# A change to a kernel

A Trainium2 kernel in Tile. Each change is traced through the code before it is run; then its result is given, and at the end why.

## The inputs

From the reference program:

~~~python
D_MODEL = 1024
BATCH = 1
SEQ = 256
DEPTH = 1
DEC_BATCH = 1
DEC_SEQ = 1024
PAST_LEN = 128
MIX_WIDTH = D_MODEL
MLA_WIDTH = MIX_WIDTH // 2
NA_WIDTH = MIX_WIDTH - MLA_WIDTH
MLA_HEADS = 8
MLA_V_DIM = MLA_WIDTH // MLA_HEADS
MLA_NOPE_DIM = 64
MLA_ROPE_DIM = 32
MLA_QK_DIM = MLA_NOPE_DIM + MLA_ROPE_DIM
Q_LORA_RANK = 384
KV_LORA_RANK = 256
ROPE_THETA = 10000.0
Q_BLOCK = 128
NA_HEADS = 8
NA_HEAD_DIM = NA_WIDTH // NA_HEADS
GRID_W = 64
NA_KH = 8
NA_KW = 16
IN_COLS = Q_LORA_RANK + KV_LORA_RANK + MLA_ROPE_DIM + 3 * NA_WIDTH
D_FF = int(math.ceil(8 * D_MODEL / 3 / 256)) * 256
EPS = 1e-6
NEG_INF = -1e30
kernel_name = "hymba_mla_natten_encoder"
_drawn_inputs = setup_inputs
def setup_inputs(seed: int = 0) -> dict:
    key = jax.random.key(seed)
    ks = jax.random.split(key, 20)
    f32 = jnp.float32
    def w(k, shape, fan_in):
        return jax.random.normal(k, shape, f32) * (fan_in ** -0.5)
    def gain(k, shape):
        return 1.0 + 0.05 * jax.random.normal(k, shape, f32)
    L = DEPTH
    return {
        "x_prompt": jax.random.normal(ks[0], (BATCH, SEQ, D_MODEL), f32),
        "x_sample": jax.random.normal(ks[1], (DEC_BATCH, DEC_SEQ, D_MODEL), f32),
        "attn_norm_g": gain(ks[2], (L, D_MODEL)),
        "w_in": w(ks[3], (L, D_MODEL, IN_COLS), D_MODEL),
        "q_norm_g": gain(ks[4], (L, Q_LORA_RANK)),
        "kv_norm_g": gain(ks[5], (L, KV_LORA_RANK)),
        "w_uq": w(ks[6], (L, Q_LORA_RANK, MLA_HEADS * MLA_QK_DIM), Q_LORA_RANK),
        "w_ukv": w(ks[7], (L, KV_LORA_RANK, MLA_HEADS * (MLA_NOPE_DIM + MLA_V_DIM)), KV_LORA_RANK),
        "na_rpb": 0.1 * jax.random.normal(ks[8], (L, NA_HEADS, 2 * NA_KH - 1, 2 * NA_KW - 1), f32),
        "mla_out_g": gain(ks[9], (L, MLA_WIDTH)),
        "na_out_g": gain(ks[10], (L, NA_WIDTH)),
        "w_o": w(ks[11], (L, MIX_WIDTH, D_MODEL), MIX_WIDTH),
        "ffn_norm_g": gain(ks[12], (L, D_MODEL)),
        "w_gate": w(ks[13], (L, D_MODEL, D_FF), D_MODEL),
        "w_up": w(ks[14], (L, D_MODEL, D_FF), D_MODEL),
        "w_down": w(ks[15], (L, D_FF, D_MODEL), D_FF),
        "final_norm_g": gain(ks[16], (D_MODEL,)),
    }
def setup_inputs(seed=0):
    import zlib
    import numpy as np
    out = dict(_drawn_inputs(seed))
    spreads = {}
    factors = {}
    for name, (base, spread) in spreads.items():
        noise = np.random.default_rng([zlib.crc32(name.encode()), seed]).standard_normal(out[name].shape)
        drawn = base * np.exp(spread * noise) if base else spread * noise
        out[name] = __import__('jax').numpy.asarray(drawn.astype(out[name].dtype))
    for name, factor in factors.items():
        out[name] = (out[name] * factor).astype(out[name].dtype)
    return out
~~~

## The kernel

This version passes the check below. Parts that the changes do not touch are left out, as marked.

~~~python
import math
from contextlib import ExitStack
import numpy as np
import concourse.bass as bass
import concourse.tile as tile
from concourse import mybir
from concourse.masks import make_identity
from concourse._compat import with_exitstack
F32 = mybir.dt.float32
F32R = mybir.dt.float32r
AF = mybir.ActivationFunctionType
ALU = mybir.AluOpType
AX = mybir.AxisListType
PSUM = bass.MemoryType.PSUM
P = 128
D = 1024
NTOK_P, NTOK_S = 256, 1024
NTOK = NTOK_P + NTOK_S
NT = NTOK // P
KC = D // P
QR, KVR, RD = 384, 256, 32
CW = QR + KVR + RD
HEADS = 8
PAIRS = HEADS // 2
DH = 64
DFF = 2816
NF = DFF // P
# ... lines 28 to 33 left out
def encoder_trunk(ctx: ExitStack, tc: tile.TileContext, x_tm, x_T, g_attn, w_c, w_v, w_qk,
# ... lines 35 to 45 left out
    xm_d = [tc.dram_tile([P, D], F32, name=f"xm_d{t}") for t in range(NT)]
    def pool(name, bufs=1, side=None, space=None):
        kw = {"reuse_waits": "tile"}
        if side:
            kw["side"] = side
        if space:
            kw["space"] = space
        return tc.alloc_tile_pool(name=name, bufs=bufs, **kw)
    def load(out, in_):
        nc.sync.dma_start(out=out, in_=in_)
# ... lines 56 to 66 left out
    make_identity(nc, ident)
    ones = const.tile([P, P], F32, name="ones")
    nc.vector.memset(ones, 1.0)
    mhalf = const.tile([P, 2], F32, name="mhalf")
    nc.vector.memset(mhalf, -0.5)
    def rstd_of(out, ss, n):
        w = out.shape[1]
        nc.gpsimd.tensor_scalar(out=out, in0=ss, scalar1=1.0 / n, scalar2=EPS,
                                op0=ALU.mult, op1=ALU.add)
        nc.gpsimd.tensor_tensor(out=out, in0=out, in1=mhalf[:, 0:w], op=ALU.pow)
    def split_w(hi, lo, raw):
        nc.gpsimd.tensor_scalar(out=hi, in0=raw, scalar1=1.0, scalar2=1.0, op0=ALU.mult,
                                op1=ALU.mult)
        nc.gpsimd.tensor_tensor(out=lo, in0=raw, in1=hi, op=ALU.subtract)
    def split_ps(hi, lo, ps):
        i = nc.scalar.copy(out=hi, in_=ps)
        nc.vector.tensor_sub(out=lo, in0=ps, in1=hi)
        return i.ins
    def split_ps_scaled(hi, lo, ps, s):
        nc.scalar.activation(hi, ps, AF.Copy, scale=s)
        nc.vector.scalar_tensor_tensor(out=lo, in0=ps, scalar=s, in1=hi,
                                       op0=ALU.mult, op1=ALU.subtract)
    def mm3(out, sh, sl, mh, ml, first, last):
        nc.tensor.matmul(out, lhsT=sh, rhs=mh, start=first, stop=False)
        nc.tensor.matmul(out, lhsT=sh, rhs=ml, start=False, stop=False)
        nc.tensor.matmul(out, lhsT=sl, rhs=mh, start=False, stop=last)
    p1 = pool("p1")
    hT_h = p1.tile([P, KC, NTOK], F32R, name="hT_h")
    hT_l = p1.tile([P, KC, NTOK], F32R, name="hT_l")
    rb = pool("rb", side="right")
    ra = pool("ra", side="right")
    rx = pool("rx")
    pa = pool("pa", space=PSUM)
    px = pool("px", space=PSUM, side="right")
    ga = p1.tile([P, KC], F32, name="ga")
    gq_b = ra.tile([P, QR + KVR], F32, name="gq_b")
    ck = ra.tile([P, NT, RD], F32, name="ck")
    sk = ra.tile([P, NT, RD], F32, name="sk")
    wr = ra.tile([P, 2, 3, 256], F32R, name="wr")
    wc, step = [], {}
    HOLD = {(0, 768): (7, 2), (1, 0): (8, 2), (1, 256): (9, 0), (1, 768): (9, 1)}
    NU = 3
    def split_g(h, l, raw, kc):
        nc.scalar.activation(h, raw, AF.Copy, scale=ga[:, kc:kc + 1])
        nc.vector.scalar_tensor_tensor(out=l, in0=raw, scalar=ga[:, kc:kc + 1], in1=h,
                                       op0=ALU.mult, op1=ALU.subtract)
    def load_wc(kc):
        nm = ("wqk_raw", "wqk_h", "wqk_l", "wqk_h", "wqk_l")
        raw = (rb.tile([P, KC, P], F32, name=nm[kc], bufs=1 if kc == 0 else 2)
               .rearrange("p a b -> p (a b)")[:, 0:CW] if kc < 5 else
               rx.tile([P, CW], F32, name="wc_raw", bufs=2))
        load(raw, w_c[kc])
        h = ra.tile([P, CW], F32R, name=f"wc_h{kc}")
        l = ra.tile([P, CW], F32R, name=f"wc_l{kc}")
        split_g(h, l, raw, kc)
        wc.append((h, l))
    def split_x(t, xT, q=None):
        ks = slice(0, KC) if q is None else slice(4 * q, 4 * q + 4)
        sl = (slice(None), ks, slice(t * P, (t + 1) * P))
        nc.scalar.copy(out=hT_h[sl], in_=xT[:, ks])
        nc.vector.tensor_sub(out=hT_l[sl], in0=xT[:, ks], in1=hT_h[sl])
    def load_half(t, xT, q):
        load(xT[:, 4 * q:4 * q + 4], x_T[t, :, 4 * q:4 * q + 4])
    def rms_x(t):
        x = rx.tile([P, D], F32, name="x", bufs=2)
        load(x, x_tm[t * P:(t + 1) * P, :])
# ... lines 133 to 137 left out
    def scale_x(t, xT, r):
        rm = ra.tile([P, P], F32, name="r_m", bufs=1)
        nc.gpsimd.tensor_scalar(out=rm, in0=ones, scalar1=r, scalar2=1.0, op0=ALU.mult,
                                op1=ALU.mult)
# ... lines 142 to 145 left out
    def norm_tile(t):
        xT = (rb.tile([P, KC, P], F32, name="wqk_h", bufs=2) if t in (3, 4) else
              rx.tile([P, KC, P], F32, name="xT", bufs=3))
        load(xT, x_T[t])
        scale_x(t, xT, rms_x(t))
    def latents(t, r0=None):
        ts_ = slice(t * P, (t + 1) * P)
        pq = pa.tile([P, QR], F32, name="lat", bufs=4)
        pk = pa.tile([P, QR], F32, name="lat", bufs=4)[:, 0:KVR + RD]
        for kc in range(KC):
            wh, wl = wc[kc]
            f, e = kc == 0, kc == KC - 1
            mm3(pq, hT_h[:, kc, ts_], hT_l[:, kc, ts_], wh[:, 0:QR], wl[:, 0:QR], f, e)
            mm3(pk, hT_h[:, kc, ts_], hT_l[:, kc, ts_], wh[:, QR:], wl[:, QR:], f, e)
# ... lines 160 to 165 left out
        if r0 is None:
            nc.scalar.copy(out=c[:, 0:QR], in_=pq)
            nc.vector.tensor_copy(out=c[:, QR:], in_=pk)
        else:
            nc.scalar.activation(c[:, 0:QR], pq, AF.Copy, scale=r0)
            nc.vector.tensor_scalar(out=c[:, QR:], in0=pk, scalar1=r0, scalar2=1.0,
                                    op0=ALU.mult, op1=ALU.mult)
        nc.gpsimd.tensor_tensor(out=t2[:, 0:16], in0=kr[:, 16:32], in1=sk[:, t, 0:16], op=ALU.mult)
        nc.gpsimd.tensor_tensor(out=t2[:, 16:32], in0=kr[:, 0:16], in1=sk[:, t, 16:32], op=ALU.mult)
        nc.gpsimd.tensor_tensor(out=kr, in0=kr, in1=ck[:, t], op=ALU.mult)
        nc.scalar.activation(junk, c[:, 0:QR], AF.Square, accum_out=ss[:, 0:1])
        nc.scalar.activation(junk[:, 0:KVR], c[:, QR:QR + KVR], AF.Square, accum_out=ss[:, 1:2])
        nc.gpsimd.tensor_scalar(out=r[:, 0:1], in0=ss[:, 0:1], scalar1=1.0 / QR, scalar2=EPS,
                                op0=ALU.mult, op1=ALU.add)
        nc.gpsimd.tensor_scalar(out=r[:, 1:2], in0=ss[:, 1:2], scalar1=1.0 / KVR, scalar2=EPS,
                                op0=ALU.mult, op1=ALU.add)
        nc.gpsimd.tensor_tensor(out=r, in0=r, in1=mhalf, op=ALU.pow)
        nc.vector.scalar_tensor_tensor(out=c[:, 0:QR], in0=c[:, 0:QR], scalar=r[:, 0:1],
                                       in1=gq_b[:, 0:QR], op0=ALU.mult, op1=ALU.mult)
        nc.vector.scalar_tensor_tensor(out=c[:, QR:QR + KVR], in0=c[:, QR:QR + KVR],
                                       scalar=r[:, 1:2], in1=gq_b[:, QR:],
                                       op0=ALU.mult, op1=ALU.mult)
        nc.gpsimd.tensor_tensor(out=kr, in0=kr, in1=t2, op=ALU.add)
        stg = ra.tile([P, 2, 6, P], F32R, name="stg", bufs=2)
        tq = pa.tile([P, 4, P], F32, name="trc")
        for i in range(4):
            step[t, 0] = nc.tensor.transpose(tq[:, i], c[:, i * P:(i + 1) * P], ident).ins
# ... lines 193 to 195 left out
        step[t, 1] = nc.tensor.transpose(tk[0:RD, 1], c[:, 5 * P:5 * P + RD], ident).ins
# ... lines 197 to 202 left out
    def load_wr():
        for c in range(3):
            raw = rx.tile([P, CW], F32, name="wc_raw", bufs=2)[:, 0:256]
            load(raw, w_qr[:, c])
            split_w(wr[:, 0, c], wr[:, 1, c], raw)
    def rope_q(t, stg):
        ts_ = slice(t * P, (t + 1) * P)
        bank = pa.tile([P, 512], F32, name="pr")
        pr = bank[:, 0:256]
        for c in range(3):
            mm3(pr, stg[:, 0, c], stg[:, 1, c], wr[:, 0, c], wr[:, 1, c], c == 0, c == 2)
# ... lines 214 to 223 left out
        nc.gpsimd.tensor_tensor(out=t1, in0=t1, in1=t2, op=ALU.add)
        tr = bank[:, 256:].rearrange("p (g t) -> p g t", g=2)
        for g in range(2):
            step[t, 2] = nc.tensor.transpose(tr[:, g], t1[:, 4 * g:4 * g + 4].rearrange("p h d -> p (h d)"), ident).ins
        sr = ra.tile([P, 2, 2, P], F32R, name="sr", bufs=2)
        split_ps_scaled(sr[:, 0], sr[:, 1], tr, QSCALE)
        for s in range(2):
            store_r(rope_d[:, s, :, ts_].rearrange("g p t -> p g t"), sr[:, s])
    xu = [rx.tile([P, KC, P], F32, name="xT", bufs=3) for _ in range(NU)]
    load_half(0, xu[0], 0)
    load(ga, g_attn)
    split_x(0, xu[0], 0)
    halves = [(t, q) for t in range(NU) for q in range(2)][1:]
    for kc in range(KC):
# ... lines 238 to 244 left out
    load(gq_b[:, 0:QR], g_q.partition_broadcast(P))
    load(gq_b[:, QR:], g_kv.partition_broadcast(P))
    load(ck, cos_k)
    load(sk, sin_k)
    load_wr()
    for t in range(NT):
        if NU < t + 3 < NT:
# ... lines 252 to 255 left out
        if t + 3 == NT:
# ... lines 257 to 263 left out
    def qk_weights(i):
        raw = rb.tile([P, KC, P], F32, name="wqk_raw")
        load(raw, w_qk[i])
        wh = rb.tile([P, KC, P], F32R, name="wqk_h", bufs=2)
        wl = rb.tile([P, KC, P], F32R, name="wqk_l", bufs=2)
        nc.gpsimd.tensor_tensor(out=raw, in0=raw, op=ALU.mult,
                                in1=ga.unsqueeze(2).to_broadcast([P, KC, P]))
        split_w(wh, wl, raw)
        wqk[i] = wh, wl
    def qk_ftile(i):
        wh, wl = wqk[i]
        dst = rq if (i // 2) % 2 == 0 else rc
        nm = "qk"[i % 2]
        ab = [dst.tile([P, NTOK], F32R, name=f"{nm}{x}") for x in "ab"]
        kl = dst.tile([P, NTOK], F32R, name="kl") if nm == "k" else None
        for c0, cn in CHUNKS:
            o = pj.tile([P, 512], F32, name="pj", bufs=2)[:, 0:cn]
            sl = slice(c0, c0 + cn)
            with ExitStack() as es:
                if (i, c0) in HOLD:
                    es.enter_context(tc.issue_after(step[HOLD[i, c0]]))
                for kc in range(KC):
                    mm3(o, wh[:, kc], wl[:, kc], hT_h[:, kc, sl], hT_l[:, kc, sl],
                        kc == 0, kc == KC - 1)
            for u in range(2):
                own, oth = slice(64 * u, 64 * u + 64), slice(64 - 64 * u, 128 - 64 * u)
                if nm == "q":
                    nc.scalar.activation(ab[u][own, sl], o[own], AF.Copy, scale=NSCALE)
                    nc.vector.scalar_tensor_tensor(out=ab[u][oth, sl], in0=o[own], scalar=NSCALE,
                                                   in1=ab[u][own, sl], op0=ALU.mult,
                                                   op1=ALU.subtract)
                else:
                    nc.scalar.copy(out=ab[u][own, sl], in_=o[own])
                    nc.scalar.copy(out=ab[u][oth, sl], in_=o[own])
                    nc.vector.tensor_sub(out=kl[own, sl], in0=o[own], in1=ab[u][own, sl])
# ... lines 299 to 305 left out
    V = rV.tile([P, NT, 512], F32, name="V")
    rv = pool("rv", side="right")
    wv = []
    for kc in range(KC):
        raw = rv.tile([P, 512], F32, name="wv_raw", bufs=6)
        load(raw, w_v[kc])
        h = rv.tile([P, 512], F32R, name=f"wv_h{kc}")
        l = rv.tile([P, 512], F32R, name=f"wv_l{kc}")
        split_g(h, l, raw, kc)
        wv.append((h, l))
    for t in range(NT):
        ts_ = slice(t * P, (t + 1) * P)
        pv = pb.tile([P, 512], F32, name="na_t", bufs=2)
        for kc in range(KC):
            mm3(pv, hT_h[:, kc, ts_], hT_l[:, kc, ts_], wv[kc][0], wv[kc][1],
                kc == 0, kc == KC - 1)
        nc.scalar.copy(out=V[:, t], in_=pv)
# ... lines 323 to 329 left out
    load(mi_s[:, 0], m_int)
    load(mi_s[:, 1], m_edge)
# ... lines 332 to 335 left out
    load(mp_s, m_prompt)
    def na_bias(p):
        g = rcm.tile([P, 16, 2, 24], F32, name="g_s")
        ls = PAIRS * 31 * 62
        for qr in range(16):
            off = rpb_s.offset + p * 31 * 62 + (15 - qr) * 62 + 7
            src = bass.AP(rpb_s.tensor, off, [[ls - 1, 8], [31, 32], [1, 24]])
            load(g[8 * qr:8 * qr + 8].rearrange("p r h j -> p (r h) j"), src)
        bs = rc.tile([P, 2, 2, 384], F32, name="b_s")
        for hh in range(2):
            gv = g[:, :, hh, :].rearrange("p r (g j) -> p g r j", j=8)
            for e in range(2):
                for gg in range(3):
                    nc.gpsimd.tensor_tensor(
# ... lines 350 to 352 left out
                        op=ALU.add)
# ... lines 354 to 356 left out
        for T in range(2):
            for qr in range(4):
                off = rpb_p.offset + p * 7 * 254 + (3 - qr) * 254 + 63 - 32 * T
                src = bass.AP(rpb_p.tensor, off, [[lp - 1, 32], [127, 8], [1, 64]])
                load(gp[32 * qr:32 * qr + 32, T].rearrange("p r h c -> p (r h) c"), src)
            for hh in range(2):
                for u in range(2):
                    us = slice(u * P, (u + 1) * P)
                    nc.gpsimd.tensor_tensor(
                        out=bp[:, T, hh, us].rearrange("p (r c) -> p r c", r=4),
                        in0=gp[:, T, :, hh, 32 * u:32 * u + 32],
                        in1=mp_s[:, T, us].rearrange("p (r c) -> p r c", r=4), op=ALU.add)
        return bs, bp
    def na_pair(p, bs, bp):
        (qa, qb, _), (ka, kb, kl) = qk[2 * p], qk[2 * p + 1]
        units = [("s", j) for j in range(8)] + [("p", j) for j in range(2)]
        for n_unit, (kind, j) in enumerate(units):
# ... lines 374 to 383 left out
            nm = rc.tile([P, 2], F32, name="na_m", bufs=3)
            o = pb.tile([P, 2, DH], F32, name="na_o", bufs=2)
            for hh in range(2):
                hs = slice(64 * hh, 64 * hh + 64)
                s = pb.tile([P, 384], F32, name="na_s", bufs=2)[:, 0:n]
                qs, ks = slice(qt * P, qt * P + P), slice(k0, k0 + n)
# ... lines 390 to 396 left out
                elif j == 0:
                    bias = bs[:, hh, 1, P:3 * P]
                elif j == 7:
# ... lines 400 to 403 left out
                nc.vector.tensor_tensor_reduce(out=sb, in0=s, in1=bias, scale=-1.0, scalar=3e38,
                                               op0=ALU.add, op1=ALU.min,
                                               accum_out=nm[:, hh:hh + 1])
                nc.scalar.activation(sb, sb, AF.Exp, scale=-1.0, bias=nm[:, hh:hh + 1],
# ... lines 408 to 412 left out
                if hh == 0:
                    nc.scalar.copy(out=pt, in_=tp)
# ... lines 415 to 417 left out
                for i, kt in enumerate(kts):
# ... lines 419 to 442 left out
    for nm in ("lc", "lw", "ke", "kp", "qp", "qA", "lv0", "qC", "p2"):
        rslot[nm] = pool(nm)
        lstack.append(rslot[nm])
    for nm in ("lv1", "ko", "rp", "qB"):
        rslot[nm] = pool(nm, side="right")
        lstack.append(rslot[nm])
    lc, lw, p2, rp = (rslot[nm] for nm in ("lc", "lw", "p2", "rp"))
# ... lines 450 to 456 left out
    def small_w(src, n):
        raw = lw.tile([P, 512], F32, name="w2_raw", bufs=2)
        rv_ = raw[:, 0:n * P].rearrange("p (a b) -> p a b", b=P)
        load(rv_, src)
# ... lines 461 to 464 left out
    for c in range(2):
        raw = lw.tile([P, 512], F32, name="w2_raw", bufs=2)
        load(raw, w_uv[c])
        wt = q_slot[0][c]
        split_w(wt[:, 0], wt[:, 1], raw)
        wv2.append(wt)
    cT = [[None] * 5 for _ in range(2)]
# ... lines 472 to 479 left out
    for t in range(NT):
        ts_ = slice(t * P, (t + 1) * P)
        pv = pv2.tile([P, 512], F32, name="pv2", bufs=2)
        for c in range(2):
            mm3(pv, cT[0][3 + c][:, ts_], cT[1][3 + c][:, ts_], wv2[c][:, 0], wv2[c][:, 1],
# ... lines 485 to 487 left out
        vt.append(v)
# ... lines 489 to 505 left out
    def put_q(x, i, ps):
        rs = slice(64 * i, 64 * i + 64)
        split_ps_scaled(x[rs, 0], x[rs, 1], ps[rs], QSCALE)
    def project_chunk(w, c0, nk, ch):
        ps = pv2.tile([P, 512], F32, name="pv2", bufs=2)
        a, n = CHUNKS[ch]
        for k in range(nk):
            mm3(ps[:, 0:n], w[:, 0, k], w[:, 1, k], cT[0][c0 + k][:, a:a + n],
                cT[1][c0 + k][:, a:a + n], k == 0, k == nk - 1)
        return ps
    def project_first():
# ... lines 517 to 524 left out
        for ch in range(3):
            ps = project_chunk(wk, 3, 2, ch)
            for i in range(2):
                rs = slice(64 * i, 64 * i + 64)
                x = K[i][0] if ch == 0 else K[i][1][:, :, 512 * (ch - 1):512 * ch]
                split_ps(x[rs, 0], x[rs, 1], ps[rs, 0:CHUNKS[ch][1]])
        for ch in (1, 0):
            ps = project_chunk(wq, 0, 3, ch)
            for i in range(2):
                put_q(Q[i][ch], i, ps[:, 0:CHUNKS[ch][1]])
# ... lines 535 to 538 left out
    cur = project_first()
# ... lines 540 to 544 left out
    def s_tile(which=None):
        i = s_count[0] % 2 if which is None else which
        s_count[0] = i + 1
        return (ppa, ppb)[i].tile([P, 1024], F32, name=f"S{i}")
    def project(w, c0, nk, parts=(0, 1, 2)):
# ... lines 550 to 553 left out
        for k in range(nk):
            for n, (i, m) in enumerate(((0, 0), (0, 1), (1, 0))):
                for o, a, w_ in outs:
                    nc.tensor.matmul(o, lhsT=w[:, i, k], rhs=cT[m][c0 + k][:, a:a + w_],
                                     start=k == 0 and n == 0, stop=k == nk - 1 and n == 2)
        return pP, pS
    def project_pair(p):
# ... lines 561 to 565 left out
        for i in range(2):
            rs = slice(64 * i, 64 * i + 64)
            for x, ps in zip(K[i], (pP, pS)):
                split_ps(x[rs, 0], x[rs, 1], ps[rs])
# ... lines 570 to 574 left out
    def project_rest(p, Q, wq):
        for i in range(2):
            Q[i].append(q_tile(p, i, 2))
        _, pS = project(wq, 0, 3, (2,))
        for i in range(2):
            put_q(Q[i][2], i, pS[:, 512:])
    def attend(p, Q, K, c_lo, c_hi, sample):
# ... lines 582 to 587 left out
        for c in range(c_lo, c_hi):
            at = p2.tile([P, 2, P], F32, name="at", bufs=2)
            for i in range(2):
# ... lines 591 to 593 left out
                l = p2.tile([P, 2], F32, name="ml", bufs=3)
                nm = p2.tile([P, 2], F32, name="mm", bufs=3)
                if sample:
                    pt = [[rp.tile([P, 4, 256], F32R, name="PT", bufs=6) for _ in range(ngrp)]
                          for _ in range(2)]
# ... lines 599 to 601 left out
                for u in range(2):
                    us = slice(u * P, (u + 1) * P)
                    qs = slice(q0 + u * P, q0 + (u + 1) * P)
                    S = s_tile()[:, 0:ntok]
                    for a in range(0, ntok, step):
                        mm3(S[:, a:a + step], q[:, 0, qs], q[:, 1, qs],
                            k[:, 0, a:a + step], k[:, 1, a:a + step], True, True)
                    nc.vector.reduce_max(out=nm[:, u:u + 1], in_=S, axis=AX.X, negate=True)
                    ex = p2.tile([P, 1024], F32, name="ex", bufs=2)[:, 0:ntok]
                    nc.scalar.activation(ex, S, AF.Exp, bias=nm[:, u:u + 1], scale=1.0,
# ... lines 612 to 627 left out
                nc.scalar.copy(out=os_, in_=oT)
                op = pp.tile([P, 512], F32, name="o", bufs=2)[:, 0:256]
                for u in range(2):
                    us = slice(u * P, (u + 1) * P)
                    nc.tensor.transpose(op[:, us], os_[:, us], ident)
                ob = p2.tile([P, 2, 2, DH], F32, name="ob", bufs=2)
                nc.scalar.copy(out=ob.rearrange("p u s d -> p (u s d)"), in_=op)
                r = p2.tile([P, 2], F32, name="mr", bufs=3)
                nc.vector.reciprocal(r, l)
                nc.gpsimd.tensor_tensor(out=ob[:, :, 0], in0=ob[:, :, 0], in1=ob[:, :, 1],
                                        op=ALU.add)
                nc.gpsimd.tensor_tensor(out=at[:, :, i * DH:(i + 1) * DH], in0=ob[:, :, 0],
                                        in1=r.unsqueeze(2).to_broadcast([P, 2, DH]),
                                        op=ALU.mult)
            row = base + c * 256
            store(a_d[row:row + 256, p * P:(p + 1) * P].rearrange("(u t) f -> t u f", u=2), at)
    for p in range(PAIRS):
        attend(p, cur[0], cur[1], 0, 1, True)
        if p == 0:
            project_rest(0, cur[0], cur[2])
        attend(p, cur[0], cur[1], 0, 1, False)
        nxt = project_pair(p + 1) if p + 1 < PAIRS else None
        attend(p, cur[0], cur[1], 1, 2, True)
        if nxt:
            project_rest(p + 1, nxt[0], nxt[2])
        attend(p, cur[0], cur[1], 2, 4, True)
        cur = nxt
    for x in reversed(lstack):
        x.release()
    ppb.release()
    pp.release()
    ppa.release()
    NQ = NTOK // 2
    NS = NQ // 2
    rS = pool("rS", side="right")
    rY = pool("rY", side="right")
    rA = pool("rA", side="right")
# ... lines 665 to 671 stand in the diff
    po = pool("po", space=PSUM)
    gm = rm.tile([P, KC], F32, name="gm")
    gf = rm.tile([P, KC], F32, name="gf")
    load(gm, g_mix)
    load(gf, g_ffn)
    wo = []
    for kc in range(KC):
        raw = rm.tile([P, D], F32, name="m", bufs=3)
        load(raw, w_o[kc])
        wt = rw.tile([P, 2, D], F32R, name=f"wo{kc}")
        nc.gpsimd.tensor_scalar(out=raw, in0=raw, scalar1=gm[:, kc:kc + 1], scalar2=1.0,
                                op0=ALU.mult, op1=ALU.mult)
        split_w(wt[:, 0], wt[:, 1], raw)
        wo.append(wt)
    def mix_in(t):
        ts_ = slice(t * P, (t + 1) * P)
        mx = rm.tile([P, D], F32, name="m", bufs=3)
        load(mx[:, 0:512], a_d[ts_, :])
        load(mx[:, 512:], b_d[ts_, :])
        x = rxm.tile([P, D], F32, name="x", bufs=2)
        load(x, x_tm[ts_, :])
        mn = rm.tile([P, D], F32, name="m", bufs=3)
        ss = rm.tile([P, 2], F32, name="ssm", bufs=2)
        r = rm.tile([P, 2], F32, name="rm", bufs=2)
        for i in range(2):
            hs = slice(i * 512, (i + 1) * 512)
            nc.scalar.activation(mn[:, hs], mx[:, hs], AF.Square, accum_out=ss[:, i:i + 1])
        rstd_of(r, ss, 512)
        for i in range(2):
            hs = slice(i * 512, (i + 1) * 512)
            nc.gpsimd.tensor_scalar(out=mn[:, hs], in0=mx[:, hs], scalar1=r[:, i:i + 1],
                                    scalar2=1.0, op0=ALU.mult, op1=ALU.mult)
        mT = rt.tile([P, 2, KC, P], F32R, name="mT", bufs=2)
        for q in range(2):
            tr = po.tile([P, 4, P], F32, name="trm", bufs=1)
            for i in range(4):
                kc = 4 * q + i
                nc.tensor.transpose(tr[:, i], mn[:, kc * P:(kc + 1) * P], ident)
            last_split[0] = split_ps(mT[:, 0, 4 * q:4 * q + 4], mT[:, 1, 4 * q:4 * q + 4], tr)
        return mT, x
    def out_proj(t, mT, x):
        for hf in range(2):
            hs = slice(hf * 512, (hf + 1) * 512)
            ps = po.tile([P, 512], F32, name="po", bufs=2)
            for kc in range(KC):
# ... lines 717 to 723 stand in the diff
        nc.scalar.activation(h2, x, AF.Square, accum_out=ss)
        store(xm_d[t], x)
        rstd_of(r, ss, D)
# ... lines 727 to 868 stand in the diff
        for n in AFTER.get(m, ()):
# ... lines 870 to 916 stand in the diff
    rC.release()
    rB.release()
    rA.release()
    rY.release()
    rS.release()
    pm[1].release()
    pm[0].release()
    NH = NF // 2
    NLAST = 5
    l5w, l5x, l5r = l5 = [pool("l5w"), pool("l5x"), pool("l5r")]
    r5a, r5b = r5 = [pool(nm, side="right") for nm in ("r5a", "r5b")]
    pd = pool("pd", space=PSUM)
    xs, wraw = {}, {}
    gl_b = r5a.tile([P, D], F32, name="gl_b")
    halves = r5a.tile([P, 5], F32, name="halves")
# ... lines 932 to 937 stand in the diff
            return
        dh = int(bs[0][1]) - 1
        if ("t", dh, f) not in wraw:
            pl = l5r if dh == 1 and f < NH - 1 else r5a
            wraw["t", dh, f] = pl.tile([P, 2, 512], F32, name=f"w{dh}_{f}")
        t = wraw["t", dh, f]
        ks = sorted(int(b[0]) - 1 for b in bs if int(b[1]) - 1 == dh)
        at = 2 * f + NF * dh
        load(t[:, ks[0]:ks[-1] + 1],
             w_down[at + ks[0]:at + ks[-1] + 1].rearrange("n p d -> p n d"))
        for k in ks:
            wraw[f"{k + 1}{dh + 1}", f] = t[:, k]
        load_w(m, f)
    araw = {}
    def load_a(m, f):
        araw[m, f] = r5b.tile([P, NQ], F32, name="as", bufs=4)
        load(araw[m, f], act_d[m][f])
    def act_operand(m, f):
        h = r5b.tile([P, 2, NQ], F32R, name="ah", bufs=5)
        split_f(h, araw.pop((m, f)))
        return h
    def w_operand(m, f):
        src = [wraw[b, f] for b in B_OP[m] if isinstance(b, str)]
        raw = src[0]
        if len(src) == 2:
            raw = r5b.tile([P, 512], F32, name="ws", bufs=2)
            nc.vector.tensor_tensor(out=raw, in0=src[0], in1=src[1], op=B_OP[m][1])
        w = l5w.tile([P, 2, 512], F32R, name="w", bufs=5)
        split_f(w, raw)
        return w
    def put(m, t, ps):
        for b, sign in D_OUT[m]:
            T, hf = int(b[0]) - 1, int(b[1]) - 1
            o = xs[5 * T + t][:, hf * 512:(hf + 1) * 512]
            if sign == 1:
                nc.vector.tensor_add(out=o, in0=ps, in1=o)
            else:
                nc.vector.tensor_sub(out=o, in0=o, in1=ps)
    def final(n):
# ... lines 977 to 982 left out
        nc.vector.scalar_tensor_tensor(out=yo, in0=x, scalar=r, in1=gl_b,
                                       op0=ALU.mult, op1=ALU.mult)
        store(y[n * P:(n + 1) * P, :], yo)
    def prepare(n, junk):
        x, half = xs[n], halves[:, n:n + 1]
        nc.scalar.activation(junk, x[:, 512:], AF.Square, accum_out=half)
        nc.gpsimd.tensor_tensor(out=x[:, 512:], in0=x[:, 512:], in1=gl_b[:, 512:], op=ALU.mult)
    def final_half(n):
        x, half = xs[n], halves[:, n:n + 1]
        yo = l5r.tile([P, 2, 512], F32, name=f"w1_{n}").rearrange("p a b -> p (a b)")
        ss = r5a.tile([P, 1], F32, name="ssy", bufs=3)
        r = r5a.tile([P, 1], F32, name="ry", bufs=3)
        nc.scalar.activation(yo[:, 0:512], x[:, 0:512], AF.Square, accum_out=ss)
        nc.gpsimd.tensor_tensor(out=ss, in0=ss, in1=half, op=ALU.add)
        rstd_of(r, ss, D)
        nc.vector.scalar_tensor_tensor(out=yo[:, 0:512], in0=x[:, 0:512], scalar=r,
                                       in1=gl_b[:, 0:512], op0=ALU.mult, op1=ALU.mult)
        nc.scalar.activation(yo[:, 512:], x[:, 512:], AF.Copy, scale=r)
        load(y[n * P:(n + 1) * P, 0:512], yo[:, 0:512])
        store(y[n * P:(n + 1) * P, 512:], yo[:, 512:])
# ... lines 1003 to 1008 stand in the diff
    def fetch(m, f):
        ops[m, f] = act_operand(m, f), w_operand(m, f)
    def bring(m, f):
        load_w(m, f)
        load_a(m, f)
        for n in (f - 2,) if 2 <= f < NH - 1 else (NT - 2, NT - 1) if f == NH - 1 else ():
            if m == 3:
                xs[n] = l5x.tile([P, D], F32, name="x5", bufs=10)
                load(xs[n][:, 512:], xm_d[n][:, 512:])
            elif m == 6:
                load(xs[n][:, 0:512], xm_d[n][:, 0:512])
        if m == 1 and f == 0:
            load(gl_b, g_fin.partition_broadcast(P))
    for step in steps[:LOADED]:
        bring(*step)
    for step in steps[:AHEAD]:
        fetch(*step)
    for i, (m, f) in enumerate(steps):
# ... lines 1027 to 1030 left out
        if f == 0:
            ps = [pd.tile([P, 512], F32, name="d", bufs=8) for _ in range(5)]
# ... lines 1033 to 1035 left out
        for t in range(5):
            ts_ = slice(t * P, (t + 1) * P)
            for g in group:
                h, w = ops[m, g]
                mm3(ps[t], h[:, 0, ts_], h[:, 1, ts_], w[:, 0], w[:, 1], g == 0, g == NH - 1)
            if f == NH - 1:
                put(m, t, ps[t])
                if m == 5:
                    prepare(t, ps[t])
                elif m == 4:
                    final(5 + t)
                elif m == 7:
# ... lines 1048 to 1058 left out
def _constants():
    po, so = _order()
    inv = (np.float32(10000.0) ** (-np.arange(0, RD, 2, dtype=np.float32) / np.float32(RD))).astype(np.float32)
    pos = np.concatenate([po, so]).astype(np.float32)
# ... lines 1063 to 1065 left out
    s2 = np.concatenate([-s, s], axis=1)
    out = {
        "cos_k": c2.reshape(NT, P, RD).transpose(1, 0, 2),
        "sin_k": s2.reshape(NT, P, RD).transpose(1, 0, 2),
# ... lines 1070 to 1080 left out
    kc = ((np.arange(256) // P) * 32 + np.arange(256) % 32).reshape(1, 1, 256)
    cs = np.clip(qc - 8, 0, 48)
    out["m_prompt"] = np.where((kc >= cs) & (kc < cs + 16), 0.0, NEG).transpose(1, 0, 2)
    return {k: np.ascontiguousarray(v, dtype=np.float32) for k, v in out.items()}
def _layout(inp):
    a = {k: np.asarray(v) for k, v in inp.items()}
    po, so = _order()
# ... lines 1088 to 1091 left out
    f["x_tm"] = np.concatenate([a["x_prompt"][0][po], a["x_sample"][0][so]], axis=0)
    f["x_T"] = f["x_tm"].reshape(NT, P, KC, P).transpose(0, 3, 2, 1)
    f["g_attn"] = a["attn_norm_g"][0].reshape(KC, P).T
# ... lines 1095 to 1109 left out
    f["g_mix"] = np.concatenate([a["mla_out_g"][0], a["na_out_g"][0]]).reshape(KC, P).T
    f["w_o"] = a["w_o"][0].reshape(KC, P, D)
    f["g_ffn"] = a["ffn_norm_g"][0].reshape(KC, P).T
# ... lines 1113 to 1121 left out
def kernel(**inputs):
# ... lines 1123 to 1127 left out
    for name in _ORDER:
        arrays[f"in_{name}_dram"] = f[name]
        args.append(nc.dram_tensor(f"in_{name}_dram", f[name].shape,
                                   mybir.dt.from_np(f[name].dtype), kind="ExternalInput").ap())
    args.append(nc.dram_tensor("out_0_dram", (NTOK, D), F32, kind="ExternalOutput").ap())
# ... lines 1133 to 1136 left out
    po, so = _order()
    yp = np.empty((1, NTOK_P, D), got.dtype)
    ys = np.empty((1, NTOK_S, D), got.dtype)
    yp[0, po] = got[:NTOK_P]
    ys[0, so] = got[NTOK_P:]
    return yp, ys
~~~

## The check

Each version is built for the chip and then run in the instruction-level simulator with its race detector on. The run must end, and the outputs must be finite and agree with the reference within bounds. A version can fail by a data race, a semaphore race, a deadlock, NaN or inf, wrong values, a read of memory that it has not written, or a refusal by the build. The simulator fills memory that was never written with NaN and refuses most reads of bytes that still belong to an earlier tile. Tile gives a tile its slot at its first write; tiles of one tag take their slots in the order in which the code first writes them, while other ready work may be reordered; a deadlock over slots is found when the kernel is built.

## Change 1, to the kernel above

~~~diff
--- before.py
+++ after.py
@@ -665,7 +665,7 @@
     rB = pool("rB", side="right")
     rC = pool("rC", side="right")
     S = {1: [rS.tile([P, 4, NQ], F32R, name="S1", bufs=2) for x in "hl"],
-         3: [rC.tile([P, 4, NQ], F32R, name="S3", bufs=2) for x in "hl"]}
+         2: [rC.tile([P, 4, NQ], F32R, name="S2", bufs=2) for x in "hl"]}
     R = {b: (rA if b[0] == "1" else rB).tile([P, 4, NQ], F32, name="zA" if b[0] == "1" else "zB",
                                              bufs=2) for b in ("11", "12", "21", "22")}
     rw, rm, rxm, rt = r3 = [pool(nm) for nm in ("r3w", "r3m", "r3x", "r3t")]
@@ -717,7 +717,7 @@
                 mm3(ps, mT[:, 0, kc], mT[:, 1, kc], wo[kc][:, 0, hs], wo[kc][:, 1, hs],
                     kc == 0, kc == KC - 1)
             nc.vector.tensor_add(out=x[:, hs], in0=ps, in1=x[:, hs])
-    def ffn_in(t, x, sum1=None):
+    def ffn_in(t, x):
         h2 = rm.tile([P, D], F32, name="m", bufs=3)
         ss = rm.tile([P, 1], F32, name="ssh", bufs=2)
         r = rm.tile([P, 1], F32, name="rh", bufs=2)
@@ -727,142 +727,120 @@
         nc.vector.tensor_scalar(out=h2, in0=x, scalar1=r, scalar2=1.0, op0=ALU.mult,
                                 op1=ALU.mult)
         c0 = (t % 5) * P
-        def evacuate(eng, q, tr, add=None):
-            for i in range(4):
-                s = gf[:, 4 * q + i:4 * q + i + 1]
-                o = R[f"{q + 1}{t // 5 + 1}"][:, i, c0:c0 + P]
-                if add is not None:
-                    eng.scalar_tensor_tensor(out=sum1[:, i], in0=tr[:, i], scalar=s,
-                                             in1=add[:, i, c0:c0 + P], op0=ALU.mult, op1=ALU.add)
-                elif eng is nc.scalar:
-                    eng.activation(o, tr[:, i], AF.Copy, scale=s)
-                else:
-                    eng.tensor_scalar(out=o, in0=tr[:, i], scalar1=s, scalar2=1.0,
-                                      op0=ALU.mult, op1=ALU.mult)
+        cs = slice(c0, c0 + P)
         tr = []
         for q in range(2):
-            tr.append(po.tile([P, 4, P], F32, name="trm" if t in order[-2:] and q else "trh",
-                              bufs=1))
+            tr.append(po.tile([P, 4, P], F32, name="trm" if t >= NT - 2 and q else "trh", bufs=1))
             for i in range(4):
                 kc = 4 * q + i
                 nc.tensor.transpose(tr[q][:, i], h2[:, kc * P:(kc + 1) * P], ident)
-            if sum1 is None:
-                evacuate(nc.vector if q else nc.scalar, q, tr[q])
-            elif q == 0:
-                evacuate(nc.vector, 0, tr[0], R["22"])
-        if sum1 is not None:
-            out = split_S(1, slice(c0, c0 + P), sum1)
-            with tc.issue_after(out[0]):
-                evacuate(nc.scalar, 0, tr[0])
-            evacuate(nc.vector, 1, tr[1])
-            return out
-    B_OP = {1: ("11", ALU.add, "22"), 3: ("12", ALU.subtract, "22"), 6: ("11", ALU.add, "12"),
-            5: ("22",), 2: ("11",), 4: ("21", ALU.subtract, "11"), 7: ("21", ALU.add, "22")}
-    SUM = {6: R["12"], 4: R["11"], 7: R["21"], 5: R["22"], 2: R["11"]}
-    def sum_S(m, cs, eng, out=None):
-        a, op, b = B_OP[m]
-        return eng.tensor_tensor(out=SUM[m][:, :, cs] if out is None else out,
-                                 in0=R[a][:, :, cs], in1=R[b][:, :, cs], op=op).ins
+            for i in range(4):
+                s = gf[:, 4 * q + i:4 * q + i + 1]
+                o = R[f"{q + 1}{t // 5 + 1}"][:, i, cs]
+                if t < 5 and q:
+                    nc.vector.tensor_scalar(out=o, in0=tr[q][:, i], scalar1=s, scalar2=1.0,
+                                            op0=ALU.mult, op1=ALU.mult)
+                else:
+                    nc.scalar.activation(o, tr[q][:, i], AF.Copy, scale=s)
+                if t >= 5:
+                    d = R["12" if q else "11"][:, i, cs]
+                    nc.vector.scalar_tensor_tensor(out=d, in0=tr[q][:, i], scalar=s, in1=d,
+                                                   op0=ALU.mult, op1=ALU.subtract)
+        if t < 5:
+            split_S(1, cs)
+            split_S(2, cs)
+            return
+        eng = nc.vector if t == NT - 1 else nc.gpsimd
+        nm = ("A21", "A22", "sum", "sum", "A12")[t - 5]
+        T2[t - 5] = rY.tile([P, 4, P], F32, name=nm, bufs=2 if nm == "sum" else 1)
+        eng.tensor_tensor(out=T2[t - 5], in0=R["22"][:, :, cs], in1=R["11"][:, :, cs],
+                          op=ALU.subtract)
+        return eng.tensor_tensor(out=R["21"][:, :, cs], in0=R["21"][:, :, cs], in1=T2[t - 5],
+                                 op=ALU.subtract).ins
+    SRC = {1: R["11"], 2: R["21"], 7: R["12"], 4: R["21"], 5: R["11"], 3: R["22"]}
+    T2 = {}
     def split_S(m, cs, src=None):
-        src = SUM[m][:, :, cs] if src is None else src
+        src = SRC[m][:, :, cs] if src is None else src
         i0 = nc.scalar.copy(out=S[m][0][:, :, cs], in_=src)
         i1 = nc.vector.tensor_sub(out=S[m][1][:, :, cs], in0=src, in1=S[m][0][:, :, cs])
         return i0.ins, i1.ins
-    def make_S(m, cs, eng):
-        tmp = rY.tile([P, 4, P], F32, name="sum", bufs=2)
-        sum_S(m, cs, eng, tmp)
-        return split_S(m, cs, tmp)
-    A_OP = {1: ("11", ALU.add, "22"), 3: ("11",), 6: ("21", ALU.subtract, "11"),
-            5: ("11", ALU.add, "12"), 2: ("21", ALU.add, "22"), 4: ("22",),
-            7: ("12", ALU.subtract, "22")}
-    def load_A(src, fp, blocks, at=None):
-        A = {}
-        for b in blocks:
-            nm = at[b] if at else b
-            A[b] = rY.tile([P, 4, P], F32, name=f"A{nm}", bufs=2 if nm == "11" else 1)
-            load(A[b], src[fp, int(b[0]) - 1, int(b[1]) - 1])
-        return A
-    def operand(A, m):
-        if len(A_OP[m]) == 1:
-            raw = A[A_OP[m][0]]
-        else:
-            a, op, b = A_OP[m]
-            raw = rY.tile([P, 4, P], F32, name="sum", bufs=2)
-            nc.gpsimd.tensor_tensor(out=raw, in0=A[a], in1=A[b], op=op)
+    def split_A(raw):
         hi = rY.tile([P, 4, P], F32R, name="wc", bufs=6)
         lo = rY.tile([P, 4, P], F32R, name="wc", bufs=6)
         i0 = nc.scalar.copy(out=hi, in_=raw)
         i1 = nc.gpsimd.tensor_tensor(out=lo, in0=raw, in1=hi, op=ALU.subtract)
         return hi, lo, i0.ins, i1.ins
+    def load_A(i, fp, b, out=None):
+        if out is None:
+            out = rY.tile([P, 4, P], F32, name=f"A{b}", bufs=2 if b == "11" else 1)
+        load(out, src[i][fp, int(b[0]) - 1, int(b[1]) - 1])
+        return out
+    def sum_A(out, a, b, op=ALU.subtract):
+        nc.gpsimd.tensor_tensor(out=out, in0=a, in1=b, op=op)
+    def operand(A, m, s2=None):
+        if m == 6:
+            A["s1"] = rY.tile([P, 4, P], F32, name="sum", bufs=2)
+            A["s2"] = rY.tile([P, 4, P], F32, name="sum", bufs=2) if s2 is None else s2
+            sum_A(A["s1"], A["21"], A["22"], ALU.add)
+            sum_A(A["s2"], A["s1"], A["11"])
+            w = split_A(A["s2"])
+            sum_A(A["s2"], A["12"], A["s2"])
+            return w
+        if m == 7:
+            sum_A(A["21"], A["11"], A["21"])
+        return split_A(A[{1: "11", 2: "12", 7: "21", 4: "22", 5: "s1", 3: "s2"}[m]])
     src = (w_gate, w_up)
-    def first(m, i):
-        at = {"11": "11", "12": "21", "21": "12", "22": "11"} if i else None
-        return operand(load_A(src[i], 0, [b for b in A_OP[m] if isinstance(b, str)], at), m)
     pm = [pool("pm0", space=PSUM, side="right")]
-    order = (0, 5, 1, 6, 2, 7, 3, 8, 9, 4)
-    cur = mix_in(order[0])
-    w31 = {}
-    for n, t in enumerate(order):
+    cur = mix_in(0)
+    A0, w0 = ({}, {}), {}
+    for t in range(NT):
         with tc.issue_after(last_split[0]):
-            nxt = mix_in(order[n + 1]) if n + 1 < NT else None
-        if n == 6:
-            w31 = {(m, i): first(m, i) for m, i in ((3, 0), (3, 1), (1, 0))}
+            nxt = mix_in(t + 1) if t + 1 < NT else None
+        if t == 6:
+            for m, i, b in ((1, 0, "11"), (2, 0, "12"), (1, 1, "11")):
+                A0[i][b] = load_A(i, 0, b)
+                w0[m, i] = operand(A0[i], m)
         out_proj(t, *cur)
-        cs = slice((t % 5) * P, (t % 5 + 1) * P)
-        if t == order[-1]:
-            w31[1, 1] = first(1, 1)
-            tmp = rY.tile([P, 4, P], F32, name="sum", bufs=2)
-            last = ffn_in(t, cur[1], tmp)
-            last_sum = sum_S(6, cs, nc.gpsimd)
-        else:
-            ffn_in(t, cur[1])
-        if t >= 5:
-            make_S(3, cs, nc.vector)
-            if t != 9:
-                make_S(1, cs, nc.gpsimd)
-                sum_S(6, cs, nc.gpsimd)
+        last = ffn_in(t, cur[1])
         cur = nxt
     for x in reversed(r3):
         x.release()
     po.release()
     pm.append(pool("pm1", space=PSUM))
-    M_OUT = {1: ((0, 0, 1), (1, 1, 1)), 3: ((0, 1, 1), (1, 1, 1)), 6: ((1, 1, 1),),
-             5: ((0, 0, -1), (0, 1, 1)), 2: ((1, 0, 1), (1, 1, -1)),
-             4: ((0, 0, 1), (1, 0, 1)), 7: ((0, 0, 1),)}
-    DONE = {5: ((0, 1),), 2: ((1, 1),), 4: ((1, 0),), 7: ((0, 0),)}
-    SEQ2 = (3, 6, 1, 5, 2, 4, 7)
+    SEQ = (1, 2, 6, 7, 4, 5, 3)
+    CHAIN = {2: 1, 4: 7, 3: 5}
+    M_OUT = {1: ((0, 1), None), 2: ((0, 0), None), 6: ((0, 1), (0, 1)), 7: ((1, 1), (0, 1)),
+             4: ((1, 0), (0, 1)), 5: ((1, 1), (1, 1)), 3: ((0, 1), (0, 1))}
+    DONE = {2: (0, 0), 4: (1, 0), 5: (1, 1), 3: (0, 1)}
     l4 = [pool("l4a"), pool("l4z"), pool("l4b")]
-    def product(C, seen, w, m, s, bank=None):
+    def product(C, w, m, s, held, bank=None):
         bank = s if bank is None else bank
-        ps = pm[bank].tile([P, 512], F32, name=f"M{bank}", bufs=4)[:, 0:NS]
+        if m not in CHAIN:
+            held[s] = pm[bank].tile([P, 512], F32, name=f"M{bank}", bufs=4)[:, 0:NS]
+        ps = held[s]
         cs = slice(s * NS, (s + 1) * NS)
         for kc in range(4):
             mm3(ps, w[0][:, kc], w[1][:, kc], S[m][0][:, kc, cs], S[m][1][:, kc, cs],
-                kc == 0, kc == 3)
-        for fi, T, sign in M_OUT[m]:
-            o = C[:, fi, T * NQ + s * NS:T * NQ + (s + 1) * NS]
-            if (fi, T, s) not in seen:
-                assert sign == 1
-                nc.scalar.copy(out=o, in_=ps)
-                seen.add((fi, T, s))
-            elif sign == 1:
-                nc.vector.tensor_add(out=o, in0=ps, in1=o)
-            else:
-                nc.vector.tensor_sub(out=o, in0=o, in1=ps)
+                kc == 0 and m not in CHAIN, kc == 3)
+        o, a = [x and C[:, x[0], x[1] * NQ + s * NS:x[1] * NQ + (s + 1) * NS] for x in M_OUT[m]]
+        if a is None:
+            nc.scalar.copy(out=o, in_=ps)
+        else:
+            nc.vector.tensor_add(out=o, in0=ps, in1=a)
     ACT_OP = {3: ("11",), 4: ("22",), 2: ("21", ALU.add, "22"), 7: ("12", ALU.subtract, "22"),
               1: ("11", ALU.add, "22"), 6: ("21", ALU.subtract, "11"),
               5: ("11", ALU.add, "12")}
-    AFTER = {2: (4, 2), 4: (7,), 7: (3, 1, 6, 5)}
-    INTO = {2: "21", 7: "12", 1: "22", 6: "11"}
+    AFTER = {4: (3, 5), 5: (4, 7, 1), 3: (2, 6)}
+    INTO = {2: "21", 1: "22", 5: "12"}
     def finish(G, U, which, m, fp):
-        for fi, T in DONE.get(m, ()):
-            cs = slice(T * NQ, (T + 1) * NQ)
-            if which == 0:
-                nc.scalar.activation(G[:, fi, cs], G[:, fi, cs], AF.Silu)
-            else:
-                nc.vector.tensor_mul(out=U[:, fi, cs], in0=U[:, fi, cs], in1=G[:, fi, cs])
+        if m not in DONE:
+            return
+        fi, T = DONE[m]
+        cs = slice(T * NQ, (T + 1) * NQ)
         if which == 0:
+            nc.scalar.activation(G[:, fi, cs], G[:, fi, cs], AF.Silu)
             return
+        nc.vector.tensor_mul(out=U[:, fi, cs], in0=U[:, fi, cs], in1=G[:, fi, cs])
         def block(X, b):
             T, fi = int(b[0]) - 1, int(b[1]) - 1
             return X[:, fi, T * NQ:(T + 1) * NQ]
@@ -870,47 +848,53 @@
             src = [block(U, b) for b in ACT_OP[n] if isinstance(b, str)]
             out = src[0]
             if len(src) == 2:
-                out = block(G, INTO[n]) if n in INTO else src[1]
+                out = block(G, INTO[n]) if n in INTO else src[0]
                 nc.vector.tensor_tensor(out=out, in0=src[0], in1=src[1], op=ACT_OP[n][1])
             (store_p if fp == NF // 2 - 1 else store)(act_d[n][fp], out)
-    last = last + w31[1, 1][2:]
-    def build_S(m, last):
-        pl, nm = {6: (l4[0], "S6"), 7: (rA, "zA")}.get(m, (l4[2], f"S{m}"))
+    def build_S(m, after):
+        pl, nm = {6: (l4[0], "S6"), 3: (rA, "zA")}.get(m, (l4[2], f"S{m}"))
         S[m] = [pl.tile([P, 4, NQ], F32R, name=nm, bufs=2) for x in "hl"]
-        for s in range(2):
-            cs = slice(s * NS, (s + 1) * NS)
+        cuts = [(slice(n * P, (n + 1) * P), T2[n]) for n in range(5)] if m == 6 else [
+            (slice(s * NS, (s + 1) * NS), None) for s in range(2)]
+        for cs, from_ in cuts:
             with ExitStack() as es:
-                for ins in last:
+                for ins in after:
                     es.enter_context(tc.issue_after(ins))
-                if m in (4, 7):
-                    sum_S(m, cs, nc.vector)
-                last = split_S(m, cs)
-    build_S(6, last)
+                after = split_S(m, cs, from_)
+    build_S(6, (last,))
     for fp in range(NF // 2):
         zp, zn = (rB, "zB") if fp % 2 else (l4[1], "z")
         G, U = C = [zp.tile([P, 2, NTOK], F32, name=zn, bufs=2) for _ in range(2)]
-        seen = (set(), set())
+        held = ({}, {})
         if fp == 0:
-            for m, i, s in ((3, 0, 0), (3, 1, 0), (1, 0, 0), (3, 0, 1), (3, 1, 1),
-                            (1, 0, 1), (1, 1, 0), (1, 1, 1)):
-                product(C[i], seen[i], w31[m, i], m, s, 0 if m == 3 else s)
-            seq = (6, 5, 2, 4, 7)
-            for n, m in enumerate(seq):
-                with tc.issue_after(last_sum):
-                    w = [first(m, i) for i in range(2)]
-                if m != 7:
-                    build_S(seq[n + 1], w[1][2:])
+            spare = [l4[2].tile([P, 4, NQ], F32R, name="S5", bufs=2).bitcast(F32)
+                     .rearrange("p a b -> p (a b)").rearrange("p (n a b) -> p n a b", n=5, b=P)
+                     for _ in range(2)]
+            at = [spare[n // 5][:, n % 5] for n in range(8)]
+            for n, (b, i) in enumerate((("12", 1), ("21", 0), ("22", 0), ("21", 1), ("22", 1),
+                                        ("12", 0))):
+                A0[i][b] = load_A(i, 0, b, at[n])
+            w0[2, 1] = operand(A0[1], 2)
+            for i in range(2):
+                for m in (1, 2):
+                    for s in range(2):
+                        product(C[i], w0[m, i], m, s, held[i], 0)
+                    finish(G, U, i, m, fp)
+            for n, m in enumerate(SEQ[2:]):
+                w = [operand(A0[i], m, at[6 + i]) for i in range(2)]
+                if m != 3:
+                    build_S(SEQ[n + 3], w[1][2:])
                 for i in range(2):
                     for s in range(2):
-                        product(C[i], seen[i], w[i], m, s)
+                        product(C[i], w[i], m, s, held[i])
                     finish(G, U, i, m, fp)
         else:
             for i in range(2):
-                A = load_A(src[i], fp, ("11", "22", "21", "12"))
-                for m in SEQ2:
+                A = {b: load_A(i, fp, b) for b in ("11", "12", "21", "22")}
+                for m in SEQ:
                     w = operand(A, m)
                     for s in range(2):
-                        product(C[i], seen[i], w, m, s)
+                        product(C[i], w, m, s, held[i])
                     finish(G, U, i, m, fp)
     for x in reversed(l4):
         x.release()
@@ -932,6 +916,8 @@
     def split_f(o, raw):
         nc.scalar.copy(out=o[:, 0], in_=raw)
         nc.vector.tensor_sub(out=o[:, 1], in0=raw, in1=o[:, 0])
+    B_OP = {1: ("11", ALU.add, "22"), 3: ("12", ALU.subtract, "22"), 6: ("11", ALU.add, "12"),
+            5: ("22",), 2: ("11",), 4: ("21", ALU.subtract, "11"), 7: ("21", ALU.add, "22")}
     def load_w(m, f):
         bs = [b for b in B_OP[m] if isinstance(b, str) and (b, f) not in wraw]
         if not bs:
@@ -1003,6 +989,7 @@
     D_OUT = {1: (("11", 1), ("22", 1)), 2: (("21", 1), ("22", -1)), 3: (("12", 1), ("22", 1)),
              4: (("11", 1), ("21", 1)), 5: (("11", -1), ("12", 1)), 6: (("22", 1),),
              7: (("11", 1),)}
+    SEQ2 = (3, 6, 1, 5, 2, 4, 7)
     AHEAD, LOADED = 2, 4
     steps = [(m, f) for m in SEQ2 for f in range(NH)]
     ops = {}
~~~

### Trace

1. Hunks in order.
- Hunk 1: S3 in `rC` becomes S2 (tag `S2`, bufs=2, same shape).
- Hunk 2: `ffn_in` loses `sum1`.
- Hunk 3: evacuation and block sums rewritten. `R` is updated in place and `T2` tiles take tags A21, A22, sum, sum, A12. `operand` and `load_A` are rewritten, and `split_A` is new. Token order is 0..9. `product` chains two products in one PSUM tile (`held`, tags M0 and M1).
- Hunk 4: `build_S` tags change, and `spare` takes two `S5` tiles for the fp=0 weight blocks.
- Hunks 5 and 6: `B_OP` and `SEQ2` are moved.

2. Hunk 1: does anything still read S[3] before it is built? S[1] and S[2] are written by `split_S(1, cs)` and `split_S(2, cs)` for t<5. S[3] is created by `build_S(3)`. All seven keys get a writer.

3. Evacuation, values. For t=0, R11 and R21 get B11 and B21.
- For t=5, q=0: `o` is R12=B12, then R11 = B12-B11.
- For t=5, q=1: R22=B22, then R12 = B22-B12.
- T2 = R22-R11 = B22-B12+B11, and R21 becomes B21-T2.
- t=9 repeats this with c0=512.

R12 is written at q=0 before it is read as `in1` at q=1. Each `scalar_tensor_tensor` has one PSUM input and one SBUF input on VectorE, which is legal. The GpSimd instructions touch only SBUF. ScalarE and VectorE both read `tr[q]`. The Trainium skill's PSUM page counts read against read in one bank as a collision, but both are accesses of one tile, so Tile orders them.

4. Algebra of the seven products.
- `operand` gives S1=A21+A22, S2=S1-A11, S4=A12-S2 and S3=A11-A21.
- m=1 puts P1 in C(0,1). m=2 chains to P1+P2 in C(0,0). m=6 makes C(0,1)=P1+P6=U2.
- m=7 gives C(1,1)=U2+P7. m=4 chains P7+A22(B21-T2) and adds U2 into C(1,0).
- m=5 completes C(1,1). m=3 chains P5+P3 and adds U2 into C(0,1).

This is the Winograd form, and the values agree.

5. Does the chained accumulation survive the read between? `kc == 0 and m not in CHAIN` leaves out start for m=2, 4 and 3. `held[s]` is a whole-bank tile with no other group in it, so no other start clears its bits. The PSUM page says that stop has no observable effect and that a synchronised mid-group read is allowed. At fp=0, four M0 tiles serve m=1 and 2. Later there are two M0 and two M1 tiles per unchained product, within bufs=4. This closes.

6. PSUM space before `po.release()`: pm0 has 4 banks, and po has trm 1, po 2 and trh 1, so 8 in all. At t=8 the order on trm is mix_in(9) twice, then ffn_in(8) q=1, then ffn_in(9) q=1, each with its readers before the next. No cycle.

7. Tags of `rY`. At t=6, A11 twice (bufs=2) and A12 once are loaded, and three wc pairs fill its six slots. T2[4] takes A12 at t=9, after A0[0]["12"] was read by its split. The fourth pair, w0[2,1], waits for pair (1,0), freed by product m=1 with i=0, which needs only S[1]. T2[2] and T2[3] hold `sum`. They are read by `build_S(6)`, which stands before the s1 tiles, so those slots come free.

8. `rA` and `rB` reuse. S3 takes the two zA slots. R12's last read is in build_S(7) and R11's is in build_S(5), both earlier than build_S(3). G and U of fp=1 take zB after build_S(4) and build_S(3) have read R21 and R22. These orders are sound.

9. `spare`, two tiles of tag `S5` in `l4[2]` with bufs=2. Each holds 4·640=2560 elements, which is 5 blocks of 4·128, so the shape fits. `at = [spare[n // 5][:, n % 5] for n in range(8)]` puts at[0..4] in spare[0] and at[5], at[6], at[7] in spare[1]. Both slots are taken by the loads, at[0] first and at[5] last.

10. Who needs the tag next? `build_S(5)` makes two more tiles with `f"S{m}"` = S5 in the same pool. The loop runs SEQ[2:]=(6,7,4,5,3) and builds SEQ[n+3]: at m=6 it builds 7, at m=7 it builds 4, at m=4 it builds 5, at m=5 it builds 3. So S5 is wanted while m=4 is in hand, and S[5] hi and lo need both slots.

11. When do the spare tiles end? spare[0] holds U's A12, then A21 and A22 of both matrices. Its last reader is `split_A(A["22"])` at m=4, before build_S(5), so that slot comes free for hi. spare[1] holds at[5] (A12 of the gate), whose last read is at m=6 in `sum_A(A["s2"], A["12"], A["s2"])`. It also holds at[6] and at[7], passed as `s2`, which carry S4 to m=3. They are read by `split_A(A["s2"])` in the last trip, m=3, after the S5 products in the code. The slot for S[5] lo is therefore not free until both m=3 splits have run.

12. Could those splits run early, since other ready work may be reordered? S4 is ready after m=6, so the data does not hold them back. They write `wc` tiles, with bufs=6, or three pairs, in code order 4a, 4b, 5a, 5b, 3a, 3b. Pair 3a can take the slots of 4b once product 4 is done. Pair 3b needs the slots of 5a. Pair 5a is released only after product(C[0], w[0], 5, s) for s=0 and 1, where mm3 reads `S[5][1]`, the lo tile.

13. The cycle is closed:
- the first write of S[5] lo waits for release of spare[1];
- spare[1] waits for the reads of at[7] in split 3b;
- split 3b's first write of wc waits for release of 5a;
- 5a waits for product 5, which reads S[5] lo.

Reordering removes no edge, because first writes within a tag keep code order. Could S[5] lo use spare[0] instead? Only two slots exist, hi is first written before lo in `split_S`, and hi lives until the last product of m=5. No third slot exists.

14. Does the view hide the use? `.bitcast(F32).rearrange` yields a view of the same tile, and `at` is only an index into it. If the tracking lost the tile, the outcome would be a read of bytes owned by another tile instead. Nothing printed suggests that it does.

15. Remaining places. `finish`: AFTER 4 uses blocks 11 and 12, which are done at m=2 and 4; AFTER 5 uses 22; AFTER 3 uses 21. The in-place `out = src[0]` for 7 writes U12 after 5 has used it, and 6 writes U21 after 2. `B_OP` is defined before `load_w`, and `SEQ2` before `steps`. These are in order.

16. Weighing. The arithmetic, the PSUM chaining and the other tag reuse hold. The `S5` slots do not: S4 of the second matrix lives in a slot that S[5] lo must take before S4 can be consumed, on every schedule. The forecast is a slot deadlock, found when the kernel is built.

Verdict before the run: it deadlocks (chance of passing: 4 in 100).

### Result

The version deadlocked.

~~~text
DeadlockException: Deadlock detected!
Tile A12_9996 (needed by I-9997, InstDMACopy from kernel.py::55) is waiting for a slot of tag 'A12' (without tag= or offset=, a tile's tag is its name) of pool 'rY' (bufs=1); all of that tag's slots are held by A12_9760.
Tile S5_9551 (needed by I-9553, InstTensorTensor from kernel.py::765) is waiting for a slot of tag 'S5' (without tag= or offset=, a tile's tag is its name) of pool 'l4b' (bufs=2); all of that tag's slots are held by S5_9271, S5_9550.
Tile zA_9622 (needed by I-9624, InstTensorTensor from kernel.py::765) is waiting for a slot of tag 'zA' (without tag= or offset=, a tile's tag is its name) of pool 'rA' (bufs=2); all of that tag's slots are held by zA_8002, zA_9621.
Tile wc_9694 (needed by I-9696, InstTensorCopy from kernel.py::770) is waiting for a slot of tag 'wc' (without tag= or offset=, a tile's tag is its name) of pool 'rY' (bufs=6); all of that tag's slots are held by wc_9613, wc_9614, wc_9617, wc_9618, wc_9690, wc_9691.
If the tiles on a line above must be live at the same time, raise bufs= for their tag or give some of them another tag.
  line 1120, in kernel: with tile.TileContext(nc, schedule_with_timeline_sim=True) as tc:
~~~

## Trying a fix

Steps 10 to 13 found it. S5_9551 is the lo tile of build_S(5); S5_9271 is spare[1], pinned by at[6] and at[7], and S5_9550 is hi. wc_9694 is split 3b, waiting on 5a (wc_9613, wc_9614). The zA and A12 lines follow. S4 needs storage outside S5; A21 and A22 idle then.

~~~diff
--- before.py
+++ after.py
@@ -871,5 +871,6 @@
                      .rearrange("p a b -> p (a b)").rearrange("p (n a b) -> p n a b", n=5, b=P)
                      for _ in range(2)]
-            at = [spare[n // 5][:, n % 5] for n in range(8)]
+            at = [spare[n // 5][:, n % 5] for n in range(6)] + [
+                rY.tile([P, 4, P], F32, name=nm, bufs=1) for nm in ("A21", "A22")]
             for n, (b, i) in enumerate((("12", 1), ("21", 0), ("22", 0), ("21", 1), ("22", 1),
                                         ("12", 0))):
~~~

spare[1] now ends with the m=6 read of at[5], before build_S(5), so S[5] lo gets its slot. The two new tiles follow T2[0] and T2[1], last read in build_S(6), and end at the m=3 splits, before the fp=1 loads that want A21 and A22. Both tags exist at that size, so no space is added. The remaining risk is a fault in code past the deadlock: chained sums, in-place finish blocks or left-out lines. Chance of passing: 85 in 100.

The patched version stopped with an error in the simulator.

~~~text
RuntimeError: I-9312: start=False matmul into M0_9284 outside an open accumulation group in that PSUM bank (none started, already stopped, or the data belongs to another group): missing start=True?
~~~

### A second try, on top of the first

The build now completes, so the S5 deadlock is gone; a fault it hid shows. M0_9284 likely holds product 1, the only unchained product before chained product 2 at fp=0; I-9312 fits product 2's matmul into it. product(1) ends with `kc == 3` as stop, closing the group, while `kc == 0 and m not in CHAIN` gives product(2) no start. Products 4 and 3 reuse the stopped tiles of 7 and 5 likewise. Step 5 relied on the hardware's bits, but the simulator requires an open group for this matmul. This try gives each product its own group, with the carried term from SBUF: C(0,1) is P1 at m=2, C(1,1) is U2+P7 at m=4, and P5 must also enter C(0,1). Withholding stop instead would make the adds read open groups, which nothing printed shows the simulator accepting.

~~~diff
--- before.py
+++ after.py
@@ -809,18 +809,16 @@
     pm.append(pool("pm1", space=PSUM))
     SEQ = (1, 2, 6, 7, 4, 5, 3)
-    CHAIN = {2: 1, 4: 7, 3: 5}
-    M_OUT = {1: ((0, 1), None), 2: ((0, 0), None), 6: ((0, 1), (0, 1)), 7: ((1, 1), (0, 1)),
-             4: ((1, 0), (0, 1)), 5: ((1, 1), (1, 1)), 3: ((0, 1), (0, 1))}
+    M_OUT = {1: ((0, 1), None), 2: ((0, 0), (0, 1)), 6: ((0, 1), (0, 1)), 7: ((1, 1), (0, 1)),
+             4: ((1, 0), (1, 1)), 5: ((1, 1), (1, 1)), 3: ((0, 1), (0, 1))}
     DONE = {2: (0, 0), 4: (1, 0), 5: (1, 1), 3: (0, 1)}
     l4 = [pool("l4a"), pool("l4z"), pool("l4b")]
     def product(C, w, m, s, held, bank=None):
         bank = s if bank is None else bank
-        if m not in CHAIN:
-            held[s] = pm[bank].tile([P, 512], F32, name=f"M{bank}", bufs=4)[:, 0:NS]
+        held[s] = pm[bank].tile([P, 512], F32, name=f"M{bank}", bufs=4)[:, 0:NS]
         ps = held[s]
         cs = slice(s * NS, (s + 1) * NS)
         for kc in range(4):
             mm3(ps, w[0][:, kc], w[1][:, kc], S[m][0][:, kc, cs], S[m][1][:, kc, cs],
-                kc == 0 and m not in CHAIN, kc == 3)
+                kc == 0, kc == 3)
         o, a = [x and C[:, x[0], x[1] * NQ + s * NS:x[1] * NQ + (s + 1) * NS] for x in M_OUT[m]]
         if a is None:
@@ -828,4 +826,7 @@
         else:
             nc.vector.tensor_add(out=o, in0=ps, in1=a)
+        if m == 5:
+            u = C[:, 0, NQ + s * NS:NQ + (s + 1) * NS]
+            nc.vector.tensor_add(out=u, in0=ps, in1=u)
     ACT_OP = {3: ("11",), 4: ("22",), 2: ("21", ALU.add, "22"), 7: ("12", ALU.subtract, "22"),
               1: ("11", ALU.add, "22"), 6: ("21", ALU.subtract, "11"),
~~~

Every product now starts and stops its own group, so the message cannot recur here. Sums stay Winograd's: P1+P2; U2+P7+P4; U2+P7+P5; U2+P5+P3. Each SBUF term is read before m=6 or m=5 changes it, and finish(3) follows both additions to C(0,1). Each product's PSUM tile ends with its reads, within bufs=4. What remains is a schedule or value fault in code the simulator had not reached. Chance of passing: 86 in 100.

The patched version passed the check.

The run confirms the combined patch in the check; it was not run on a chip, and neither edit of the second try was tested alone. It cures the build deadlock and gives each product its own group. It gives up accumulating pairs of products in PSUM, adds VectorE additions at m=5, and turns the ScalarE copy at m=2 into a VectorE addition. "Each SBUF term is read before m=6 or m=5 changes it" is too wide: m=7 reads C(0,1) after m=6 has made it U2, and m=3 reads C(0,1) after P5 enters it. Both read the value that their sum needs.

## Why change 1 failed

Two rules decide the runs. The first comes from the description of the check and from the deadlock message: a tile gets its slot at its first write, and a tag has only `bufs` slots. Before the change, the fp=0 weight blocks came through `load_A` into tags of `rY`, and no scratch data stood in the `S5` slots that `build_S` takes. A wait that runs from a slot through later work back to the same slot cannot be met by any order.

The second rule comes from the simulator's message: a matmul with start=False, as `mm3` issues it here, must fall in an open accumulation group of its bank. Before the change every call of `product` passed `kc == 0` as start and `kc == 3` as stop, so each group opened and closed in one product.

For the chip, the Trainium skill's PSUM page gives another rule: stop has no observable effect, and a matmul without start adds where the bits are set. The closed group is therefore the simulator's objection; the slot deadlock stops the build itself. The second try meets the simulator's rule and mends no fault that this page gives for the chip.

On a chip. The build stops while the instructions are being ordered, so no program exists and nothing reaches a chip.

The trace in hindsight. The forecast of a slot deadlock was right, and steps 11 to 13 decided it. Recounted: five blocks of 512 elements make 2560, six `wc` slots are three pairs, and SEQ[n+3] does give 7, 4, 5, 3.

Step 8's order is right in the code; the `zA` wait follows from the blocked build of S5. The result bears out step 14: the waits name the `S5` tiles, so the view is tracked.

Step 5 closed the chained accumulation on hardware rules alone, and its "This closes" does not hold for the check. Once the deadlock was gone, the simulator refused the chain, because product 1 had stopped its group before product 2 continued it. Step 16 repeats the fault where it says that the PSUM chaining holds. Step 5's count of two M0 and two M1 tiles fits only the later products of fp=0; from fp=1 on an unchained product of one matrix takes one of each, still within `bufs=4`. In the patched version every product has its own group, so its pass does not test a chained accumulation or a read in the middle of one.

To carry over. When scratch data is placed in views of a tile whose tag a later build reuses, find the last read of every view and check that it needs nothing that itself waits for that build. Include waits through other tags, here the six `wc` slots. When two products share an accumulation, also check that the first has not stopped the group that the second continues: the simulator tracks groups, not only the bits.
